# A change to a kernel

A Trainium2 kernel in raw Bass. Each change is traced through the code before it is run; then its result is given, and at the end why.

## The inputs

From the reference program:

~~~python
D_MODEL = 1024
BATCH = 1
SEQ = 1024
DEPTH = 1
D_MIX = D_MODEL
D_SSM = D_MIX // 2
SSM_GROUP = 16
N_SSM_GROUPS = D_SSM // SSM_GROUP
SSM_STATE = 64
N_DIR = 2
DT_MIN = 1e-3
DT_MAX = 1e-1
N_HEADS = 8
QK_NOPE_DIM = 64
QK_ROPE_DIM = 32
V_HEAD_DIM = 64
D_ATTN = N_HEADS * V_HEAD_DIM
Q_LORA_RANK = 256
KV_LORA_RANK = 128
ROPE_THETA = 10000.0
Q_BLOCK = 128
D_IN = D_SSM + Q_LORA_RANK + KV_LORA_RANK + QK_ROPE_DIM
N_EXPERTS = 64
TOP_K = 6
N_EXPERT_GROUPS = 8
TOPK_GROUPS = 4
D_EXPERT = 256
N_SHARED = 1
ROUTED_SCALE = 2.5
EXPERT_BLOCK = 128
DEEPNORM_ALPHA = (2 * DEPTH) ** 0.25
DEEPNORM_BETA = (8 * DEPTH) ** -0.25
LN_EPS = 1e-5
RMS_EPS = 1e-6
kernel_name = "hybrid_s5_mla_moe_deepnorm_encoder"
~~~

The reference program's inputs, by name, type and shape:

~~~text
x: float32 [1, 1024, 1024]
w_in: float32 [1, 1024, 928]
lam_re: float32 [1, 2, 32, 64]
lam_im: float32 [1, 2, 32, 64]
log_dt: float32 [1, 2, 32]
b_re: float32 [1, 2, 32, 64, 16]
b_im: float32 [1, 2, 32, 64, 16]
c_re: float32 [1, 2, 32, 16, 64]
c_im: float32 [1, 2, 32, 16, 64]
d_skip: float32 [1, 512]
w_glu: float32 [1, 512, 512]
b_glu: float32 [1, 512]
q_norm_g: float32 [1, 256]
w_uq: float32 [1, 256, 768]
kv_norm_g: float32 [1, 128]
w_ukv: float32 [1, 128, 1024]
w_o: float32 [1, 1024, 1024]
ln1_g: float32 [1, 1024]
ln1_b: float32 [1, 1024]
w_router: float32 [1, 1024, 64]
router_bias: float32 [1, 64]
we_gate: float32 [1, 64, 1024, 256]
we_up: float32 [1, 64, 1024, 256]
we_down: float32 [1, 64, 256, 1024]
ws_gate: float32 [1, 1024, 256]
ws_up: float32 [1, 1024, 256]
ws_down: float32 [1, 256, 1024]
ln2_g: float32 [1, 1024]
ln2_b: float32 [1, 1024]
~~~

## The kernel

This version passes the check below. Parts that the changes do not touch are left out, as marked.

~~~python
import math
from contextlib import ExitStack
import concourse.bass as bass
from concourse import mybir
f32 = mybir.dt.float32
i32 = mybir.dt.int32
u32 = mybir.dt.uint32
ALU = mybir.AluOpType
ACT = mybir.ActivationFunctionType
AX = mybir.AxisListType
P = 128
D = 1024
SEQ = 1024
T = 8
# ... lines 15 to 19 left out
CH = 16
# ... lines 21 to 23 left out
HEADS = 8
# ... lines 25 to 113 left out
def persistent(nc, ctx, k):
# ... lines 115 to 130 left out
    k.part = const[:, C_PART:C_PART + 1]
# ... lines 132 to 149 left out
def base_phases(nc, dve, k, ch, i, turns):
    sin = base_tables(k)[i][1]
    n = sin.shape[2]
    for d in range(2):
        steps = ((k.chunk[:, 0:FINE], k.chunk[:, ::FINE]), (k.chunkr[:, NC - FINE:], k.chunkr[:, FINE - 1::FINE]))[d][i]
        w = [P, G, n]
        last = nc.vector.tensor_tensor(sin[:, d * G:(d + 1) * G, :], turns[:, d * G:(d + 1) * G].unsqueeze(2).to_broadcast(w),
                                       steps.unsqueeze(1).to_broadcast(w), ALU.mult)
    ch.link(last)
    rounded = k.x[:, 0, 0:2 * G * n].rearrange("p (g n) -> p g n", n=n)
    ch.link(nc.vector.tensor_scalar(rounded, sin, ROUND, -ROUND, ALU.add, ALU.add))
    nc.vector.tensor_tensor(sin, sin, rounded, ALU.subtract).then_inc(k.ph_done, 1)
    dve.wait_ge(k.ph_done, i + 1)
def base_sines(nc, act, k, i):
    cos, sin = base_tables(k)[i]
    act.wait_ge(k.ph_done, i + 1)
    nc.scalar.activation(cos, sin, ACT.Abs).then_inc(k.abs_done, 1)
    act.wait_ge(k.abs_done, i + 1)
    nc.scalar.activation(sin, sin, ACT.Sin, scale=k.sgn2pi)
    nc.scalar.activation(cos, cos, ACT.Sin, scale=-6.2831850, bias=k.half_pi).then_inc(k.base_done, 1)
# ... lines 170 to 192 left out
def project(nc, k, block):
    DG = 2 * G
# ... lines 195 to 197 left out
    with ExitStack() as ctx:
# ... lines 199 to 218 left out
        u_done, u_read, scaled, c_turned, cT_read, own = sem("u_done"), sem("u_read"), sem("scaled"), sem("c_turned"), sem("cT_read"), sem("own")
# ... lines 220 to 229 left out
        prm = sb("prm", [P, 6, DG], f32)
# ... lines 231 to 237 left out
        p_p = p_x[:, 0, 0:4, :].rearrange("p k t -> p (k t)")
# ... lines 239 to 242 left out
        k.u_read, k.c_turned, k.cT_read = u_read, c_turned, cT_read
        @block.sync
        def _(sp):
# ... lines 246 to 272 left out
            for m in range(4):
                sp.wait_ge(u_read, 2 * m + 2)
                sp.dma_start(k.u_d[m * P:(m + 1) * P, :], uT[:, m, :]).then_inc(k.u_out, 16)
        @block.tensor
        def _(pe):
# ... lines 278 to 287 left out
            def turn_c(t):
                pe.wait_ge(scaled, t + 1)
                if t >= 2:
                    pe.wait_ge(cT_read, t - 1)
# ... lines 292 to 311 left out
            for n in range(8):
                m, half = n // 2, n % 2
                if n == 3:
                    pe.wait_ge(par_done, 1)
                    for i in range(6):
                        last = nc.tensor.transpose(p_p[:, i * DG:(i + 1) * DG], par[:, i, :], k.ident[0:DG, 0:DG])
# ... lines 318 to 328 left out
                if n >= 2:
                    pe.wait_ge(u_read, n - 1)
                for kk in range(KD):
                    last = nc.tensor.matmul(p_u[:, n % 2, :], w[:, kk, m * P:(m + 1) * P], xT[:, kk, half * 512:(half + 1) * 512],
                                            start=(kk == 0), stop=(kk == KD - 1))
                last.then_inc(u_done, 1)
            for t in range(T - 2, T):
                turn_c(t)
        @block.scalar
        def _(act):
            for t in range(T):
                act.wait_ge(x_turned, 2 * t + 2)
                nc.scalar.activation(xT[:, 4:8, t * P:(t + 1) * P], p_x[:, t % 2, 4:8, :], ACT.Copy).then_inc(xT_act, 1)
            act.wait_ge(lam_in, 80)
            nc.scalar.activation(dt[:, 1:2], dt[:, 0:1], ACT.Exp).then_inc(dt_done, 1)
            for t in range(T):
                act.wait_ge(c_read, t + 1)
                if t:
                    act.wait_ge(sq_done, 2 * t)
                nc.scalar.activation(sq[:, :], c[:, t, 0:Q_RANK], ACT.Square, accum_out=ssq[:, 0, t:t + 1]).then_inc(sq_done, 1)
                act.wait_ge(sq_done, 2 * t + 1)
                nc.scalar.activation(sq[:, 0:KV_RANK], c[:, t, Q_RANK:Q_RANK + KV_RANK], ACT.Square,
                                     accum_out=ssq[:, 1, t:t + 1]).then_inc(sq_done, 1)
            act.wait_ge(lr_done, 1)
            act.wait_ge(dt_done, 1)
            nc.scalar.activation(mag[:, :], lr[:, :], ACT.Exp, scale=dt[:, 1:2]).then_inc(mag_done, 1)
            act.wait_ge(ang_done, 1)
            nc.scalar.activation(cs[:, :, :], tmp[:, :, :], ACT.Sin).then_inc(cs_done, 1)
            act.wait_ge(ms_done, 1)
            nc.scalar.activation(rms[:, :, :], ms[:, :, :], ACT.Sqrt).then_inc(rms_done, 1)
            for n in range(8):
# ... lines 360 to 367 stand in the diff
            pool.wait_ge(k.base_done, 2)
            tables(nc, Chain(pool, own_t), k, 0)
        @block.vector
        def _(dve):
            ch = Chain(dve, own)
            tt, ts_, stt = nc.vector.tensor_tensor, nc.vector.tensor_scalar, nc.vector.scalar_tensor_tensor
            def keep_c(t):
                dve.wait_ge(c_done, t + 1)
                nc.vector.tensor_copy(c[:, t, 0:NCV], p_c[:, t % 2, 0:NCV]).then_inc(c_read, 1)
            for t in range(T):
                dve.wait_ge(x_turned, 2 * t + 1)
                nc.vector.tensor_copy(xT[:, 0:4, t * P:(t + 1) * P], p_x[:, t % 2, 0:4, :]).then_inc(xT_dve, 1)
                if t:
                    keep_c(t - 1)
            keep_c(T - 1)
            dve.wait_ge(lam_in, 80)
            ts_(lr[:, :], lr[:, :], -1e-4, None, ALU.min).then_inc(lr_done, 1)
            dve.wait_ge(dt_done, 1)
            dve.wait_ge(lr_done, 1)
            ch.link(ts_(th[:, :], li[:, :], dt[:, 1:2], None, ALU.mult))
            ch.link(ts_(turns[:, :], th[:, :], 1.0 / TWO_PI, ROUND, ALU.mult, ALU.add))
            ch.link(ts_(turns[:, :], turns[:, :], -ROUND, None, ALU.add))
            ch.link(stt(th[:, :], turns[:, :], -C1, th[:, :], ALU.mult, ALU.add))
            ch.link(stt(th[:, :], turns[:, :], -C2, th[:, :], ALU.mult, ALU.add))
            ch.link(ts_(th[:, :], th[:, :], PI, -PI, ALU.min, ALU.max))
            nc.vector.tensor_copy(tmp[:, 0, :], th[:, :])
            ch.link(stt(tmp[:, 1, :], th[:, :], -1.0, th[:, :], ALU.mult, ALU.max))
            ts_(tmp[:, 1, :], tmp[:, 1, :], -1.0, math.pi / 2, ALU.mult, ALU.add).then_inc(ang_done, 1)
# ... lines 396 to 436 left out
            dve.wait_ge(par_turned, 1)
            ch.link(nc.vector.tensor_copy(prm[:, :, :], p_p[:, 0:6 * DG].rearrange("p (i g) -> p i g", i=6)))
            dve.sem_inc(prm_kept, 1)
            nc.vector.tensor_copy(k.m8[:, :], prm[:, 5, :])
            dve.wait_ge(b_in, 64)
            wide = [P, DG, CH]
            krb, kib = prm[:, 2, :].unsqueeze(2).to_broadcast(wide), prm[:, 3, :].unsqueeze(2).to_broadcast(wide)
            ch.link(ts_(b2[:, :, :], b2[:, :, :], k.sgn, -1.0, ALU.mult, ALU.mult))
            tt(ba[:, :, :], b1[:, :, :], krb, ALU.mult)
            ch.link(tt(bb[:, :, :], b2[:, :, :], kib, ALU.mult))
            ch.link(tt(k.b1[:, :, :], ba[:, :, :], bb[:, :, :], ALU.add))
            tt(ba[:, :, :], b2[:, :, :], krb, ALU.mult)
            ch.link(tt(bb[:, :, :], b1[:, :, :], kib, ALU.mult))
            ch.link(tt(k.b2[:, :, :], ba[:, :, :], bb[:, :, :], ALU.subtract))
            nc.vector.memset(k.pw[:, 0, :, 0:1], 1.0)
            nc.vector.memset(k.pw[:, 1, :, 0:1], 0.0)
            nc.vector.tensor_copy(k.pw[:, 0, :, 1], prm[:, 0, :])
            ch.link(nc.vector.tensor_copy(k.pw[:, 1, :, 1], prm[:, 1, :]))
            for m in (1, 2, 4):
                w = [P, DG, m]
                re, im = k.pw[:, 0, :, 1:1 + m], k.pw[:, 1, :, 1:1 + m]
                sr, si = k.pw[:, 0, :, m:m + 1].to_broadcast(w), k.pw[:, 1, :, m:m + 1].to_broadcast(w)
                tt(pt[:, 0, :, 0:m], re, sr, ALU.mult)
                tt(pt[:, 1, :, 0:m], im, si, ALU.mult)
                tt(pt[:, 2, :, 0:m], re, si, ALU.mult)
                ch.link(tt(pt[:, 3, :, 0:m], im, sr, ALU.mult))
                tt(k.pw[:, 0, :, 1 + m:1 + 2 * m], pt[:, 0, :, 0:m], pt[:, 1, :, 0:m], ALU.subtract)
# ... lines 464 to 469 stand in the diff
            nc.vector.tensor_copy(k.c2[:, :, :], ci)
            ts_(k.e1[:, :, :], cr, k.sgn, None, ALU.mult)
            dve.wait_ge(g_in, 48)
            for t in range(T):
                cols = slice(t * P, (t + 1) * P)
                dve.wait_ge(c_turned, t + 1)
                nc.vector.tensor_scalar(k.cqT[:, 0, cols], p_c[:, t % 2, 0:P], gq[:, 0:1], None, ALU.mult)
                nc.vector.tensor_scalar(k.cqT[:, 1, cols], p_c[:, t % 2, P:2 * P], gq[:, 1:2], None, ALU.mult)
                nc.vector.tensor_scalar(k.ckvT[:, cols], p_c[:, t % 2, 2 * P:3 * P], gkv[:, 0:1], None, ALU.mult)
# ... lines 479 to 486 stand in the diff
    return nc.scalar.activation(k.glu_a[m], k.glu_a[m], ACT.Sigmoid, scale=GELU * CUBE)
def gelu_product(nc, k, m):
    return nc.vector.tensor_tensor(k.glu_s[m], k.glu_s[m], k.glu_a[m], ALU.mult)
def attend_and_scan(nc, k, block):
    SCALE = DQ ** -0.5
    GB = 4
    NG = 2 * GB
    S = T + 1
    NPAIR = T // 2
    with ExitStack() as ctx:
        sb, ps, sem = makers(nc, ctx, "att", k.held)
        wq, wkv, w_in = k.wq, k.wkv, k.head_in
        qT = sb("qT", [P, 2, SEQ], f32)
        v = sb("v", [P, 2, T, DV], f32)
        nmax = sb("nmax", [P, 2], f32)
        total = sb("total", [P, T], f32)
        rtotal = sb("rtotal", [P, 2, 2], f32)
        pr = sb("pr", [P, 2, SEQ], f32)
        prT = sb("prT", [P, 2, T, P], f32)
        oh = sb("oh", [P, P], f32)
        U = k.ring_a[:, :].rearrange("p (g n) -> p g n", g=G)
        vs = sb("vs", [P, NG, T, CH], f32)
        bs = sb("bs", [P, 2, NG, CH], f32)
        ed = sb("ed", [P, 2, NG, S, CH], f32)
        vsT = sb("vsT", [P, NG, P], f32)
        ysb = sb("ysb", [P, GB, NC], f32)
        ka = sb("ka", [CH, GB, 2 * T - 1, CH], f32)
        kd = sb("kd", [CH, GB, CH], f32)
        kt = sb("kt", [P, GB, T * CH], f32)
        ra = sb("ra", [P, 2, GB, NC], f32)
        cross = sb("cross", [P, GB, S, CH], f32)
        gr = sb("gr", [P, GB, NC], f32)
        gc = sb("gc", [P, NG, NC + 1], f32)
        skip = sb("skip", [P, 4], f32)
        rb = cross[:, :, :, :].rearrange("p g s c -> p (g s c)")[:, 0:GB * NC].rearrange("p (g n) -> p g n", g=GB)
        pool_cross = k.x[:, 0, 0:GB * S * CH].rearrange("p (g s c) -> p g s c", g=GB, s=S)
        p_s = ps("p_s", [P, 2, SEQ])
        p_t = ps("p_t", [P, T, P])
        p_o = ps("p_o", [P, 512])
        p_p = ps("p_p", [P, 512])
        banks = [p_s[:, 0, half * 512:(half + 1) * 512] for half in range(2)]
        quarters = p_p[:, :].rearrange("p (r n) -> p r n", r=GB)
        kT = k.kT
        part_done, part_kept, q_nope = sem("part_done"), sem("part_kept"), sem("q_nope")
        scored, topped, probs, p_turned, pT_kept = sem("scored"), sem("topped"), sem("probs"), sem("p_turned"), sem("pT_kept")
        o_done, oh_kept, o_turned, o_read, own = sem("o_done"), sem("oh_kept"), sem("o_turned"), sem("o_read"), sem("own")
        u_in, y_out, kt_in = [sem(f"u_in{i}") for i in range(2)], sem("y_out"), sem("kt_in")
        vs_done, vs_turned, vsT_kept, ed_done = sem("vs_done"), sem("vs_turned"), sem("vsT_kept"), sem("ed_done")
        k_done, k_kept, ka_done = sem("k_done"), sem("k_kept"), sem("ka_done")
        v_done, v_read, g_done, y_done, y_kept, own_s = sem("v_done"), sem("v_read"), sem("g_done"), sem("y_done"), sem("y_kept"), sem("own_s")
        skip_done, cubed, squared, own_p, yu_in = sem("skip_done"), sem("cubed"), sem("squared"), sem("own_p"), [sem(f"yu_in{m}") for m in range(4)]
        w_glu_in, skip_in = sem("w_glu_in"), sem("skip_in")
# ... lines 539 to 545 stand in the diff
            ch.link(eng.tensor_tensor(other[:, :, 0:n, :], pi.unsqueeze(3).to_broadcast(w), y.unsqueeze(2).to_broadcast(w), ALU.mult))
            return eng.tensor_tensor(out, out, other[:, :, 0:n, :], op)
        def inputs(eng, ch, other, b, d):
            dg = slice(b * GB + d * G, (b + 1) * GB + d * G)
            pw = k.pb[:, :, dg, 1:S] if d == 0 else k.pw[:, :, dg, 0:T]
            combine(eng, ch, vs[:, d * GB:(d + 1) * GB], other, pw[:, 0], pw[:, 1], k.b1[:, dg, :], k.b2[:, dg, :], ALU.add, T).then_inc(vs_done, 1)
            ch.eng.wait_ge(vs_done, b * 2 + d + 1)
        def edge(eng, ch, other, b, d):
            dg, own_rows = slice(b * GB + d * G, (b + 1) * GB + d * G), slice(d * GB, (d + 1) * GB)
            pw = (k.pw, k.pb)[d][:, :, dg, :]
            eng.tensor_copy(bs[:, b % 2, own_rows, :], k.b1[:, dg, :])
            combine(eng, ch, ed[:, b % 2, own_rows], other, pw[:, 0], pw[:, 1], k.e1[:, dg, :], k.c2[:, dg, :], ALU.subtract, S).then_inc(ed_done, 1)
# ... lines 558 to 568 stand in the diff
            sp.sem_inc(y_out, 1)
            uv = k.u_d.rearrange("(g c) (j n) -> j c g n", c=CH, j=T)
            yv = k.ys_d.rearrange("(g c) (j n) -> j c g n", c=CH, j=T)
            sp.wait_ge(k.u_out, 16 * 4)
            sp.wait_ge(k.u_read, 8)
            sp.wait_ge(k.c_turned, T)
            sp.wait_ge(k.cT_read, T)
            for i, (first, end) in enumerate(((0, 2 * GB), (2 * GB, G))):
                for j in range(T):
                    sp.dma_start(U[j * CH:(j + 1) * CH, first:end, :], uv[j][:, first:end, :]).then_inc(u_in[i], 16)
            with sp.Fori(0, HEADS // 2 - 1) as hh:
                for u in range(2):
# ... lines 581 to 593 stand in the diff
            sp.wait_ge(y_out, 16 * T * (HEADS - 2) + 1)
# ... lines 595 to 603 stand in the diff
            sp.wait_ge(skip_in, 16 * 8)
# ... lines 605 to 617 stand in the diff
                if b >= 2:
                    pool.wait_ge(g_done, 2 * (b - 1))
                tables(nc, ch, k, b)
        @block.tensor
        def _(pe):
            def scores(h, u, t):
                for half in range(2):
                    last = nc.tensor.matmul(p_s[:, t % 2, half * 512:(half + 1) * 512], qT[:, u, t * P:(t + 1) * P],
                                            kT[:, u, half * 512:(half + 1) * 512], start=True, stop=True)
                last.then_inc(scored, 1)
            def part(h, u, i, p_p=p_p):
                what = PARTS[i]
                if what == "q":
                    for kk in range(2):
                        last = nc.tensor.matmul(p_p[:, :], wq[:, u, kk, :], k.cqT[:, kk, i * 512:(i + 1) * 512],
                                                start=(kk == 0), stop=(kk == 1))
                elif what == "k":
                    for half in range(2):
                        last = nc.tensor.matmul(p_p[half * NOPE:(half + 1) * NOPE, :], wkv[:, u, 0:NOPE],
                                                k.ckvT[:, half * 512:(half + 1) * 512], start=True, stop=True)
                else:
                    for t in range(T):
                        last = nc.tensor.matmul(p_p[:, t * DV:(t + 1) * DV], k.ckvT[:, t * P:(t + 1) * P], wkv[:, u, NOPE:],
                                                start=True, stop=True)
                last.then_inc(part_done, 1)
            def turn_vs(b, d):
                pe.wait_ge(vs_done, b * 2 + d + 1)
                for r in range(GB):
                    last = nc.tensor.transpose(quarters[:, r, :], vs[:, d * GB + r].rearrange("p j c -> p (j c)"), k.ident)
                last.then_inc(vs_turned, 1)
            def kernels(b, u, d):
                pe.wait_ge(ed_done, b * 2 + 2 - d)
                for r in range(GB):
                    last = nc.tensor.matmul(p_p[QD * r:QD * r + CH, 0:P], bs[:, u, d * GB + r, :],
                                            ed[:, u, d * GB + r, d:d + T, :].rearrange("p j c -> p (j c)"), start=True, stop=True)
                last.then_inc(k_done, 1)
            def effects(b, d):
                pe.wait_ge(u_in[d], 16 * T)
                for r in range(GB):
                    last = nc.tensor.matmul(quarters[:, r, :], vsT[:, d * GB + r, :],
                                            U[:, bass.ds(b * GB + r, 1), :].rearrange("p a n -> p (a n)"), start=True, stop=True)
                last.then_inc(v_done, 1)
            def outputs(b, u):
                pe.wait_ge(kt_in, b * 16 * T + 16 * T)
                pe.wait_ge(g_done, b * 2 + 2)
                for r in range(GB):
                    out = quarters[:, r, :]
                    nc.tensor.matmul(out, kt[:, r, :], U[:, bass.ds(b * GB + r, 1), :].rearrange("p a n -> p (a n)"), start=True, stop=False)
                    for d in range(2):
                        gd = d * GB + r
                        last = nc.tensor.matmul(out, ed[:, u, gd, 1 - d:1 - d + T, :].rearrange("p j c -> p (j c)"), gc[:, gd, d:d + NC],
                                                start=False, stop=(d == 1))
                last.then_inc(y_done, 1)
            def turn_pair(pair):
                pe.wait_ge(oh_kept, pair + 1)
                nc.tensor.transpose(p_o[:, 256:256 + P], oh[:, :], k.ident).then_inc(o_turned, 1)
            def between(hh, u, t, following):
                h = hh * 2 + u
                kept = h * NP + NP
                if t == 0:
                    pe.wait_ge(vsT_kept, h * 2 + 2)
                    effects(h, 0)
                if t == 1:
# ... lines 681 to 718 stand in the diff
                    n, pair = h * T + t, h * NPAIR + t // 2
                    pe.wait_ge(probs, n + 1)
                    if t + 2 < T:
                        scores(h, u, t + 2)
                    elif following:
                        if t + 2 == T:
                            pe.wait_ge(part_kept, h * NP + 2 * NP - 1)
                        scores(h + 1, 1 - u, t + 2 - T)
                    if t and t % 2 == 0:
                        turn_pair(pair - 1)
                    if t % 2:
                        pe.wait_ge(pT_kept, n * 2)
                    for half in range(2):
                        for r in range(4):
                            j = half * 4 + r
                            last = nc.tensor.transpose(p_t[:, j, :], pr[:, t % 2, j * P:(j + 1) * P], k.ident)
                        last.then_inc(p_turned, 1)
                    between(hh, u, t, following)
                    if t % 2:
                        pe.wait_ge(pT_kept, n * 2 + 2)
                        if t == 1:
                            pe.wait_ge(part_kept, h * NP + NP)
                        pe.wait_ge(o_read, pair + 1)
                        for j in range(T):
                            for s in range(2):
# ... lines 744 to 750 stand in the diff
            pe.wait_ge(k.cT_read, 4)
            part(0, 0, 0, banks[0])
            pe.wait_ge(k.cT_read, T)
            part(0, 0, 1, p_p)
            part(0, 0, 2, banks[1])
            part(0, 0, 3, p_o)
            pe.wait_ge(part_kept, NP)
            for t in range(2):
                scores(0, 0, t)
            for d in range(2):
                if d:
                    pe.wait_ge(vsT_kept, d)
                turn_vs(0, d)
            with pe.Fori(0, HEADS // 2 - 1) as hh:
                for u in range(2):
                    head(hh, u, True)
            head(HEADS // 2 - 1, 0, True)
            head(HEADS // 2 - 1, 1, False)
        @block.scalar
        def _(act):
            def keep_part(h, u, i, p_p=p_p):
                what = PARTS[i]
                act.wait_ge(part_done, h * NP + (i + 1))
                if what == "q":
                    nc.scalar.activation(qT[0:NOPE, u, i * 512:(i + 1) * 512], p_p[0:NOPE, :], ACT.Copy, scale=SCALE).then_inc(q_nope, 1)
                elif what == "k":
                    nc.scalar.activation(kT[0:NOPE, u, 0:512], p_p[0:NOPE, :], ACT.Copy)
                    nc.scalar.activation(kT[0:NOPE, u, 512:SEQ], p_p[NOPE:2 * NOPE, :], ACT.Copy).then_inc(part_kept, 1)
                else:
                    nc.scalar.activation(v[:, u].rearrange("p t n -> p (t n)"), p_p[:, :], ACT.Copy).then_inc(part_kept, 1)
# ... lines 781 to 784 left out
            def keep_vsT(b, d):
                act.wait_ge(vs_turned, b * 2 + d + 1)
                nc.scalar.activation(vsT[:, d * GB:(d + 1) * GB, :], quarters, ACT.Copy).then_inc(vsT_kept, 1)
            def keep_kernels(b, d):
                act.wait_ge(k_done, b * 2 + 2 - d)
                for r in range(GB):
                    got = p_p[QD * r:QD * r + CH, 0:P].rearrange("c (l d) -> c l d", d=CH)
                    if d:
                        last = nc.scalar.activation(ka[:, r, 0:T, :], got, ACT.Copy)
                    else:
                        nc.scalar.activation(kd[:, r, :], got[:, 0, :], ACT.Copy)
                        last = nc.scalar.activation(ka[:, r, T:, :], got[:, 1:, :], ACT.Copy)
                last.then_inc(k_kept, 1)
            def keep_outputs(b):
                act.wait_ge(y_out, b * 16 * T + 1)
                act.wait_ge(y_done, b + 1)
                nc.scalar.activation(ysb[:, :, :], quarters, ACT.Copy).then_inc(y_kept, 1)
            def keep_pair(pair):
                act.wait_ge(o_done, pair + 1)
                nc.scalar.activation(oh[:, :], p_o[:, 0:P], ACT.Copy).then_inc(oh_kept, 1)
            def square(m):
                act.wait_ge(skip_done, m + 1)
                nc.scalar.activation(k.glu_a[m], k.glu_s[m], ACT.Square).then_inc(squared, 1)
            def head(hh, u, following):
                h = hh * 2 + u
                for t in range(T):
                    n, pair = h * T + t, h * NPAIR + t // 2
                    if following or t + 1 < T:
                        exponent(n + 1, (t + 1) % T)
# ... lines 814 to 835 stand in the diff
            act.wait_ge(k.cT_read, T)
            for i, bank in enumerate((banks[0], p_p, banks[1], p_o)):
                keep_part(0, 0, i, bank)
            exponent(0, 0)
            for d in range(2):
                keep_vsT(0, d)
            with act.Fori(0, HEADS // 2 - 1) as hh:
                for u in range(2):
                    head(hh, u, True)
            head(HEADS // 2 - 1, 0, True)
            head(HEADS // 2 - 1, 1, False)
            act.wait_ge(cubed, 1)
            gelu_sigmoid(nc, k, 0)
        @block.vector
        def _(dve):
            tt = nc.vector.tensor_tensor
            def keep_rope(h, u, i, p_p=p_p):
                cols = slice(i * 512, (i + 1) * 512)
                dve.wait_ge(q_nope, h * 2 + i + 1)
                nc.vector.scalar_tensor_tensor(qT[NOPE:P, u, cols], p_p[NOPE:P, :], SCALE, k.rope[NOPE:P, cols],
                                               ALU.mult, ALU.mult).then_inc(part_kept, 1)
            def top(n, t):
                dve.wait_ge(scored, n + 1)
                nc.vector.tensor_reduce(nmax[:, t % 2:t % 2 + 1], p_s[:, t % 2, :], AX.X, ALU.max, negate=True).then_inc(topped, 1)
            def finish(ch, h, i):
                dve.wait_ge(o_turned, h * NPAIR + i + 1)
                ch.link(nc.vector.reciprocal(rtotal[:, i % 2, :], total[:, 2 * i:2 * i + 2]))
                for s in range(2):
# ... lines 864 to 869 left out
            def unturn(ch, b, u, d):
# ... lines 871 to 876 left out
                dve.sem_inc(v_read, 1)
                ch.link(tt(ra[:, d], ra[:, d], rb, ALU.subtract))
            def scan(ch, b, d):
                for r in range(GB):
                    decay = k.m8[:, bass.ds(b * GB + d * G + r, 1)].to_broadcast([P, NC])
                    src, out = ra[:, d, r, :], gr[:, r, :]
                    if d:
                        src, out = src[:, ::-1], out[:, ::-1]
                    last = nc.vector.tensor_tensor_scan(out, decay, src, 0.0, ALU.mult, ALU.add)
                ch.link(last)
            def turn(ch, b, u, d):
                own_rows, off = slice(d * GB, (d + 1) * GB), 1 - d
                out = gc[:, own_rows, off:off + NC]
                tt(out, gr[:, :, :], k.cos_t[u][:, own_rows, :], ALU.mult)
                crossed(ch, gr, k.sin_t[u][:, own_rows, :])
                tt(out, out, rb, ALU.add).then_inc(g_done, 1)
                dve.wait_ge(g_done, b * 2 + d + 1)
            def add_kernels(b):
                dve.wait_ge(k_kept, b * 2 + 2)
                tt(ka[:, :, T - 1, :], ka[:, :, T - 1, :], kd[:, :, :], ALU.add).then_inc(ka_done, 1)
            def skipped(m):
                y = k.glu_s[m]
                dve.wait_ge(yu_in[m], 32)
                if m == 0:
                    dve.wait_ge(skip_in, 16 * 8)
                nc.vector.scalar_tensor_tensor(y, k.glu_a[m], skip[:, m:m + 1], y, ALU.mult, ALU.add).then_inc(skip_done, 1)
            def cube(m):
                dve.wait_ge(squared, m + 1)
                gelu_cube(nc, k, m).then_inc(cubed, 1)
            def head(hh, u, following):
                h = hh * 2 + u
# ... lines 908 to 915 stand in the diff
                        unturn(chs, h, u, t)
                    if t and t % 2 == 0:
                        finish(ch, h, t // 2 - 1)
# ... lines 919 to 929 stand in the diff
                    if following and t == 5:
                        turn(chs, h, u, 1)
                    if not following:
                        if t in (4, 5, 6):
                            skipped(t - 4)
                        if t in (6, 7):
                            cube(t - 6)
                finish(ch, h, NPAIR - 1)
                assert ch.n == NPAIR, ch.n
                assert chs.n == STATE_LINKS, chs.n
                if not following:
                    cube(2)
                    skipped(3)
            dve.wait_ge(k.c_turned, T)
            dve.wait_ge(k.u_read, 8)
            dve.wait_ge(k.cT_read, T)
            nc.vector.memset(gc[:, 0:GB, 0:1], 0.0)
            nc.vector.memset(gc[:, GB:NG, NC:NC + 1], 0.0)
# ... lines 948 to 962 stand in the diff
                    head(hh, u, True)
            head(HEADS // 2 - 1, 0, True)
            head(HEADS // 2 - 1, 1, False)
def shared_gate_up(nc, k, n, part, sums):
    half, f = n // KF, n % KF
    for kk in range(KD):
        last = nc.tensor.matmul(sums[:, part * 512:(part + 1) * 512], k.ws_gu[:, kk, part * F + f * P:part * F + (f + 1) * P],
                                k.x1T[:, kk, half * 512:(half + 1) * 512], start=(kk == 0), stop=(kk == KD - 1))
    return last
def load_gate_up(eng, k, slot, expert):
    one = bass.ds(expert, 1)
    for part, w in enumerate((k.we_gate, k.we_up)):
        eng.dma_start(k.moe_gu[slot][:, part, :], w[0].rearrange("e (p k) f -> e p (k f)", k=KD)[one].rearrange("e p w -> (e p) w")).then_inc(k.gu_in[slot], 16)
def load_down(eng, k, slot, expert):
    eng.dma_start(k.moe_dn[slot][:, :], k.we_down[0].rearrange("e (p k) n -> e p (k n)", k=KF)[bass.ds(expert, 1)].rearrange("e p w -> (e p) w")).then_inc(k.dn_in[slot], 16)
def load_expert(eng, k, slot, expert):
    load_gate_up(eng, k, slot, expert)
    load_down(eng, k, slot, expert)
def mix_norm_route(nc, k):
    with ExitStack() as ctx:
        sb, ps, sem = makers(nc, ctx, "mix", k.held)
        w_o = k.mix_w
        w_r = sb("w_r", [P, KD, N_EXPERTS], f32)
        r_bias = sb("r_bias", [P, N_EXPERTS], f32)
        g1 = sb("g1", [P, D], f32)
        b1 = sb("b1", [P, D], f32)
        oT = sb("oT", [P, 2, 4, P], f32)
# ... lines 990 to 1045 left out
        def _(sp):
# ... lines 1047 to 1055 left out
            for part in range(BLOCKS // P):
                sp.dma_start(k.slot_d[part * P * P:(part + 1) * P * P, :].rearrange("(b s) o -> b (s o)", s=P),
# ... lines 1058 to 1096 left out
        def _(pe):
# ... lines 1098 to 1167 left out
            def shared(n, part):
# ... lines 1169 to 1172 left out
                last = shared_gate_up(nc, k, n, part, p_m[:, n % 2, :])
                if part:
# ... lines 1175 to 1193 left out
            for n in range(2, 4):
                for part in range(2):
                    shared(n, part)
# ... lines 1197 to 1248 left out
        def _(dve):
# ... lines 1250 to 1357 left out
            ch.link(nc.vector.tensor_scalar(le[:, :], over_end[:, :], k.part, None, ALU.is_le))
# ... lines 1359 to 1362 left out
            ch.link(nc.vector.scalar_tensor_tensor(where[:, 2:3], where[:, 2:3], -1.0, k.part, ALU.mult, ALU.add))
# ... lines 1364 to 1780 left out
def kernel(**inputs):
# ... lines 1782 to 1786 left out
    for name in _INS:
        a = _np.ascontiguousarray(inputs[name])
# ... lines 1789 to 1797 left out
~~~

## The check

Each version is built for the chip and then run in the instruction-level simulator with its race detector on. The run must end, and the outputs must be finite and agree with the reference within bounds. A version can fail by a data race, a semaphore race, a deadlock, NaN or inf, wrong values, a read of memory that it has not written, or a refusal by the build. The simulator fills memory that was never written with NaN and refuses most reads of bytes that still belong to an earlier tile.

## Change 1, to the kernel above

~~~diff
--- before.py
+++ after.py
@@ -360,8 +360,8 @@
                 m, half = n // 2, n % 2
                 act.wait_ge(u_done, n + 1)
                 nc.scalar.activation(uT[:, m, half * 512:(half + 1) * 512], p_u[:, n % 2, :], ACT.Copy).then_inc(u_read, 1)
-                if n >= 6:
-                    base_sines(nc, act, k, n - 6)
+                if n in (5, 6):
+                    base_sines(nc, act, k, n - 5)
         @block.gpsimd
         def _(pool):
             pool.wait_ge(x_turned, 2 * T)
@@ -464,6 +464,8 @@
                 ch.link(tt(k.pw[:, 1, :, 1 + m:1 + 2 * m], pt[:, 2, :, 0:m], pt[:, 3, :, 0:m], ALU.add))
             for i in range(2):
                 ch.link(nc.vector.tensor_copy(k.pb[:, i, :, :], k.pw[:, i, :, ::-1]))
+            for i in range(2):
+                base_phases(nc, dve, k, ch, i, prm[:, 4, :])
             dve.wait_ge(cm_turned, 1)
             cr = p_x[:, 0].rearrange("p a (g c) -> p (a g) c", c=CH)
             ci = p_x[:, 1].rearrange("p a (g c) -> p (a g) c", c=CH)
@@ -479,8 +481,6 @@
                 for u in range(2):
                     last = nc.vector.tensor_copy(k.kT[NOPE:P, u, cols], p_c[NOPE:P, t % 2, 3 * P:4 * P])
                 last.then_inc(cT_read, 1)
-                if t in (1, 3):
-                    base_phases(nc, dve, k, ch, t // 2, prm[:, 4, :])
 def gelu_cube(nc, k, m):
     return nc.vector.scalar_tensor_tensor(k.glu_a[m], k.glu_a[m], 1.0 / CUBE, k.glu_s[m], ALU.add, ALU.mult)
 def gelu_sigmoid(nc, k, m):
@@ -539,7 +539,7 @@
         PARTS = ("q", "q", "k", "v")
         NP = len(PARTS)
         STATE_LINKS = 2 * 4
-        FIRST = 4
+        FIRST = 2
         def combine(eng, ch, out, other, pr, pi, x, y, op, n):
             w = [P, GB, n, CH]
             eng.tensor_tensor(out, pr.unsqueeze(3).to_broadcast(w), x.unsqueeze(2).to_broadcast(w), ALU.mult)
@@ -558,11 +558,12 @@
             ch.eng.wait_ge(ed_done, b * 2 + 2 - d)
         @block.sync
         def _(sp):
-            def batch(b):
+            def send_kernels(b):
                 sp.wait_ge(ka_done, b + 1)
                 for j in range(T):
                     sp.dma_start(kt[j * CH:(j + 1) * CH, :, :],
                                  ka[:, :, T - 1 - j:2 * T - 1 - j, :].rearrange("c g l d -> c g (l d)")).then_inc(kt_in, 16)
+            def send_outputs(b):
                 sp.wait_ge(y_kept, b + 1)
                 for j in range(T):
                     sp.dma_start(yv[j][:, bass.ds(b * GB, GB), :], ysb[j * CH:(j + 1) * CH, :, :]).then_inc(y_out, 16)
@@ -581,13 +582,15 @@
                     h = hh * 2 + u
                     sp.wait_ge(part_done, h * NP + NP)
                     load_heads(sp, k, h + 2, u)
-                    batch(h)
+                    send_kernels(h)
+                    send_outputs(h)
             sp.dma_start(k.glu_w[:, :, :], k.w_glu[0].rearrange("(k p) n -> p k n", p=P)).then_inc(w_glu_in, 16)
             for m in range(4):
                 rows = slice(m * P, (m + 1) * P)
                 sp.dma_start(skip[:, m:m + 1], k.d_skip[0, rows].rearrange("(p o) -> p o", o=1)).then_inc(skip_in, 16)
                 sp.dma_start(k.glu_b[:, m:m + 1], k.b_glu[0, rows].rearrange("(p o) -> p o", o=1)).then_inc(skip_in, 16)
-            batch(HEADS - 2)
+            send_kernels(HEADS - 2)
+            send_outputs(HEADS - 2)
             sp.wait_ge(k.tab_made, HEADS)
             for m in range(4):
                 sp.dma_start(k.glu_a[m], k.u_d[m * P:(m + 1) * P, :]).then_inc(yu_in[m], 16)
@@ -595,9 +598,10 @@
             sp.wait_ge(g_done, 2 * (HEADS - 1))
             for m in range(2):
                 sp.dma_start(k.glu_s[m], k.ys_d[m * P:(m + 1) * P, :]).then_inc(yu_in[m], 16)
+            send_kernels(HEADS - 1)
             sp.wait_ge(g_done, 2 * HEADS)
             sp.dma_start(k.glu_s[2], k.ys_d[2 * P:3 * P, :]).then_inc(yu_in[2], 16)
-            batch(HEADS - 1)
+            send_outputs(HEADS - 1)
             sp.wait_ge(y_out, 16 * T * HEADS + 1)
             sp.dma_start(k.glu_s[3], k.ys_d[3 * P:4 * P, :]).then_inc(yu_in[3], 16)
             sp.wait_ge(w_glu_in, 16)
@@ -605,13 +609,16 @@
         @block.gpsimd
         def _(pool):
             ch = Chain(pool, own_p)
+            pool.wait_ge(k.u_read, 8)
+            pool.wait_ge(k.cT_read, T)
+            for d in (1, 0):
+                edge(nc.gpsimd, ch, pool_cross, 0, d)
+            pool.wait_ge(vs_done, 2)
             for b in range(1, HEADS):
                 for d in range(2):
                     pool.wait_ge(vs_turned, 2 * (b - 1) + d + 1)
                     inputs(nc.gpsimd, ch, pool_cross, b, d)
-                if b == 1:
-                    pool.wait_ge(ed_done, 2)
-                else:
+                if b >= 2:
                     pool.wait_ge(y_done, b - 1)
                 for d in (1, 0):
                     edge(nc.gpsimd, ch, pool_cross, b, d)
@@ -681,38 +688,39 @@
                     pe.wait_ge(v_read, h * 2 + 1)
                     effects(h, 1)
                 if t == 2:
+                    pe.wait_ge(v_read, h * 2 + 2)
+                    kernels(h, u, 1)
+                if t == 3:
                     pe.wait_ge(k_kept, h * 2 + 1)
                     kernels(h, u, 0)
+                if t == 4 and following:
+                    pe.wait_ge(part_kept, kept + 1)
+                    part(h + 1, 1 - u, 1)
+                if t == 5 and following:
+                    pe.wait_ge(part_kept, kept + 2)
+                    part(h + 1, 1 - u, 2)
+                if t == 5 and not following:
+                    pe.wait_ge(k_kept, h * 2 + 2)
+                    outputs(h, u)
+                if t == 6 and following:
+                    pe.wait_ge(part_kept, kept + NP)
+                    outputs(h, u)
+                if t == 7 and following:
+                    pe.wait_ge(y_kept, h + 1)
+                    turn_vs(h + 1, 0)
+            def behind(hh, u, t, following):
+                h = hh * 2 + u
+                kept = h * NP + NP
                 if t == 3 and following:
                     pe.wait_ge(w_in[1 - u], (hh + u) * 64 + 64)
                     pe.wait_ge(k_kept, h * 2 + 2)
                     part(h + 1, 1 - u, 0)
-                if t == 4 and following:
-                    pe.wait_ge(part_kept, kept + 2)
-                    part(h + 1, 1 - u, 2)
                 if t == 5 and following:
                     pe.wait_ge(part_kept, kept + 3)
                     part(h + 1, 1 - u, 3)
-                if t == 5 and not following:
-                    pe.wait_ge(k_kept, h * 2 + 2)
-                    outputs(h, u)
-                if t == 6 and following:
+                if t == 7 and following:
                     pe.wait_ge(vsT_kept, h * 2 + 3)
-                    outputs(h, u)
-                if t == 7 and following:
-                    pe.wait_ge(y_kept, h + 1)
                     turn_vs(h + 1, 1)
-            def behind(h, u, t, following):
-                kept = h * NP + NP
-                if t == 1:
-                    pe.wait_ge(v_read, h * 2 + 2)
-                    kernels(h, u, 1)
-                if t == 3 and following:
-                    pe.wait_ge(part_kept, kept + 1)
-                    part(h + 1, 1 - u, 1)
-                if t == 5 and following:
-                    pe.wait_ge(part_kept, kept + NP)
-                    turn_vs(h + 1, 0)
             def head(hh, u, following):
                 h = hh * 2 + u
                 for t in range(T):
@@ -744,7 +752,7 @@
                                 last = nc.tensor.matmul(p_o[s * DV:(s + 1) * DV, 0:P], v[:, u, j, :], prT[:, s, j, :],
                                                         start=(j == 0), stop=(j == T - 1))
                         last.then_inc(o_done, 1)
-                        behind(h, u, t, following)
+                        behind(hh, u, t, following)
                 turn_pair(pair)
             pe.wait_ge(w_in[0], 64)
             pe.wait_ge(k.u_read, 8)
@@ -814,22 +822,20 @@
                     for half in range(2):
                         act.wait_ge(p_turned, 2 * n + half + 1)
                         nc.scalar.activation(prT[:, t % 2, 4 * half:4 * half + 4, :], p_t[:, 4 * half:4 * half + 4, :], ACT.Copy).then_inc(pT_kept, 1)
-                    if t == 2:
-                        keep_kernels(h, 0)
-                    if following and t in (3, 4, 5):
-                        keep_part(h + 1, 1 - u, (0, 2, 3)[t - 3])
+                    if t in (2, 3):
+                        keep_kernels(h, 3 - t)
+                    if following and t in (4, 5):
+                        keep_part(h + 1, 1 - u, t - 3)
                     if t == (6 if following else 5):
                         keep_outputs(h)
                     if following and t == 7:
-                        keep_vsT(h + 1, 1)
+                        keep_vsT(h + 1, 0)
                     if t % 2:
                         keep_pair(pair)
-                    if t == 1:
-                        keep_kernels(h, 1)
-                    if following and t == 3:
-                        keep_part(h + 1, 1 - u, 1)
-                    if following and t == 5:
-                        keep_vsT(h + 1, 0)
+                    if following and t in (3, 5):
+                        keep_part(h + 1, 1 - u, 0 if t == 3 else 3)
+                    if following and t == 7:
+                        keep_vsT(h + 1, 1)
                     if not following and t in (5, 6, 7):
                         square(t - 5)
             act.wait_ge(k.c_turned, T)
@@ -908,8 +914,10 @@
                 ch = Chain(dve, own, h * NPAIR)
                 chs = Chain(dve, own_s, h * STATE_LINKS + FIRST)
                 for t in range(T):
-                    if following and t == 4:
-                        keep_rope(h + 1, 1 - u, 1)
+                    if t == 4:
+                        add_kernels(h)
+                        if following:
+                            keep_rope(h + 1, 1 - u, 0)
                     if following or t + 2 < T:
                         top(h * T + (t + 2), (t + 2) % T)
                     if t < 2:
@@ -919,11 +927,10 @@
                     if t == 2:
                         scan(chs, h, 0)
                     if t == 3:
-                        add_kernels(h)
                         turn(chs, h, u, 0)
+                    if t == 4:
                         if following:
-                            keep_rope(h + 1, 1 - u, 0)
-                    if t == 4:
+                            keep_rope(h + 1, 1 - u, 1)
                         scan(chs, h, 1)
                         if not following:
                             turn(chs, h, u, 1)
@@ -948,15 +955,13 @@
             dve.sem_inc(o_read, 1)
             dve.wait_ge(k.u_out, 16 * 4)
             chs = Chain(dve, own_s)
-            inputs(nc.vector, chs, cross, 0, 0)
             dve.wait_ge(k.rope_in, 16)
             keep_rope(0, 0, 0, banks[0])
+            keep_rope(0, 0, 1, p_p)
+            inputs(nc.vector, chs, cross, 0, 0)
+            top(0, 0)
             inputs(nc.vector, chs, cross, 0, 1)
-            keep_rope(0, 0, 1, p_p)
-            for t in range(2):
-                top(t, t)
-            for d in (1, 0):
-                edge(nc.vector, chs, cross, 0, d)
+            top(1, 1)
             assert chs.n == FIRST
             with dve.Fori(0, HEADS // 2 - 1) as hh:
                 for u in range(2):
~~~

### Trace

1. Hunks in order.
 - ACT in `project`: `base_sines` moves from n=6,7 to n=5,6 (`ph_done`, `abs_done`, `base_done`).
 - DVE: both `base_phases` move ahead of `dve.wait_ge(cm_turned, 1)` (scratch `k.x[:,0]`, `k.ph_done`).
 - `FIRST` goes from 4 to 2.
 - SP: `batch` splits into `send_kernels` and `send_outputs`. For batch 7 the kernels go before `g_done` 16.
 - Pool: it makes `edge(…,0,d)` itself (`bs`, `ed`, `pool_cross`, `ed_done`) and then waits `vs_done` 2.
 - PE, ACT: kernels move to t=2,3, parts to t=3,4,5,5, and turns of vs to t=7,7, all in bank `p_p`.
 - DVE: `add_kernels` and `keep_rope(…,0)` move to the front of t=4, and `keep_rope(…,1)` later in t=4. The prologue is reordered and its edges are gone.

2. Can `base_phases` and `base_sines` lock? ACT at n=5 has already raised `u_read` to 6, then waits `ph_done` 1. DVE reaches the phases after `par_turned` (PE, n=3) and `b_in`. The phases need neither `cm_turned` nor any `u_read` above 5 in the printed lines. PE's `turn_c(2)` needs `cT_read` 1, which DVE gives later without needing ACT n≥6. No printed edge closes a cycle. Reads are `prm[:,4,:]`, copied under `ch.link`, and chunk constants.

3. Is `k.x[:,0]` free earlier? DVE passed `keep_c(T-1)`, so `c_done` 8 has passed, which follows the x transposes if their left-out order is the natural one. Phase 1 rewrites `rounded` only after `dve.wait_ge(k.ph_done, i + 1)` for phase 0. Pool's `tables` waits `base_done` 2. Whether another project tile stands in `k.x` is in left-out lines.

4. `base_done` 2 can now precede ACT n=7. Pool's `tables(0)` may then run while PE reads `xT` and `w`. Its outputs are `k.` tables kept across phases. The lines that place them are left out, and no printed alias ties them to `xT` or `w`.

5. Pool's new `edge(0)`. It reads `k.b1, k.e1, k.c2, k.pw, k.pb`. DVE writes them all before its loop whose last copy increments `cT_read`, and `pool.wait_ge(k.cT_read, T)` closes that. The implied `c_turned` 8 comes from DVE's own wait at t=7. `pool_cross` is 4·9·16 = 576 elements. Operands are SBUF tensors, legal on GpSimd. The old code also had Pool write this scratch after `tables(b)`, but here the sequence starts sooner. The last readers by other engines are DVE's phases, closed by `base_done` 2. The end of `tables` is left out.

6. What of project tiles under `bs` and `ed`? `u_read` 8 frees `xT` and `w`, and ends the writes of `uT`; `cT_read` frees `c`. `uT` is still read by `sp.dma_start(k.u_d[...], uT[:, m, :])` until `u_out` 64. DVE waits that before its inputs, while Pool does not wait it before writing `bs` and `ed`. Do they overlap? In `att`, approximate offsets are `vs` 28.6K, `bs` 32.6K, `ed` 33.6–42.6K, `cross` near 58.6K, `gc` from 63K. DVE's memset of `gc` precedes its `u_out` wait, and ACT writes `qT` and `v` with no such wait, so `uT` (16 KiB) seems to avoid those. It may lie under `vs`/`ed`, or under `pr`/`prT`, or under `ysb` through `cross`. The project allocation is left out, so this stays open.

7. Semaphores of the prologue. `ed_done` is now Pool's only: 1 for d=1, 2 for d=0, matching `b*2+2-d`. `vs_done` 1 and 2 are DVE's, and Pool waits for 2 before adding 3, so no mixed increments. DVE links: two inputs, one each in `combine`, give chs.n = 2 = `FIRST`. Pool at b=1 writes slot 1, never used before; at b=2 `y_done` 1 frees slot 0.

8. Prologue order on DVE: ropes 0 and 1, `inputs(0,0)`, `top(0)`, `inputs(0,1)`, `top(1)`. PE waits `part_kept` 4 (two DVE, two ACT), then scores 0 and 1 without vs. So `top(0)` cannot block on the second input. `turn_vs(0,0)` writes `p_p` after `part_kept` 4, so after the rope read.

9. Bank `p_p`, head h=0. t=0 effects 0; t=1 waits `v_read` 1, effects 1; t=2 waits `v_read` 2, kernels 1; t=3 waits `k_kept` 1, kernels 0; behind t=3 waits `k_kept` 2, part 0; t=4 waits `part_kept` 5, part 1; t=5 waits 6, part 2; behind waits 7, part 3; t=6 waits 8, outputs; t=7 waits `y_kept` 1, `turn_vs(1,0)`; behind waits `vsT_kept` 3, `turn_vs(1,1)`. Next t=0 waits `vsT_kept` 4. Every writer follows the previous reader. Head 6 has the same shape (part waits 29 to 32).

10. Does ACT meet these in order? t=2 `keep_kernels(h,1)`, t=3 `keep_kernels(h,0)`, pair, part 0; t=4 part 1; t=5 part 2, pair, part 3; t=6 outputs; t=7 vsT 0, pair, vsT 1. `o_done` precedes `behind` on PE, and `keep_pair` precedes the later keep on ACT. They match.

11. DVE t=4: `add_kernels` waits `k_kept` 2h+2, ACT t=3; rope 0 waits `q_nope`, ACT end of t=3. Neither needs PE t=4. Then `top(6)` needs scores issued before `between(4)`. Part 1 follows `part_kept` from rope 0, ACT keeps it after the prT copies, and DVE's rope 1 waits after `top(6)`. ACT's `exponent` for t=5 used `top(5)` from DVE t=3. No cycle. PE at t=6 waits kept+3, and v may be pending, but `t == 1` waits kept+4 before using it.

12. Outputs at t=6 need `kt_in` and `g_done` 2h+2. `ka_done` comes at DVE t=4 and `turn(…,1)` at t=5, both ahead. `ka` is rewritten by ACT only after `keep_outputs(h)`, hence after `y_done` and `kt_in`. `kt` is refilled after `ka_done` h+2, later still.

13. Last head: SP passes `g_done` 14, loads `glu_s[0,1]`, then `send_kernels(7)` waits `ka_done` 8 from DVE t=4, placed before `skipped(0)`. PE outputs at t=5 need `kt_in` 1024 and `g_done` 16 (DVE t=4). SP then loads `glu_s[2]` for t=6, and `send_outputs(7)` follows ACT t=5. It ends.

14. Pool's order inputs(h+1) after tables(h), gated by `g_done` 2(h-1), feeds the t=7 turns. `vs_turned` for h+1 arrives later than before and delays inputs(h+2), needed at the following t=7.

15. Weighing: every printed chain closes, and no deadlock appears. The riskiest new access is Pool's early write of `bs` and `ed`. `pool.wait_ge(k.u_read, 8)` and `pool.wait_ge(k.cT_read, T)` close it for all but the `uT` stores, whose overlap is not shown. A data race there would be the first failure if any. The forecast leans to a pass.

Verdict before the run: it passes the check (chance of passing: 69 in 100).

### Result

The version passed the check. It also gave the right result on a Trainium2 chip.

## Why change 1 passed

A near version failed with a semaphore race:

~~~text
SemaphoreRace: Pool (I-1033) increments semaphore 164:att_vs_done from 2 to 3 and is not ordered after DVE (I-3125)'s wait for it >= 2, which can be met by DVE (I-3123) (incremented it to 2) and also by this update: on hardware the wait may pass after either.
~~~

From that version to this one:

~~~diff
--- before.py
+++ after.py
@@ -610,7 +610,9 @@
         def _(pool):
             ch = Chain(pool, own_p)
-            pool.wait_ge(vs_done, 1)
+            pool.wait_ge(k.u_read, 8)
+            pool.wait_ge(k.cT_read, T)
             for d in (1, 0):
                 edge(nc.gpsimd, ch, pool_cross, 0, d)
+            pool.wait_ge(vs_done, 2)
             for b in range(1, HEADS):
                 for d in range(2):
~~~

The place most easily broken is `vs_done`. DVE raises it to 1 and 2 in `inputs(nc.vector, chs, cross, 0, 0)` and `(…, 0, 1)`, and each call waits for its own count through `ch.eng.wait_ge(vs_done, b * 2 + d + 1)`. Pool raises it to 3 in `inputs(…, 1, 0)`, which is gated by `vs_turned` 1, and PE gives that after `vs_done` 1 alone.

Before the change, PE's `pe.wait_ge(part_kept, NP)` also carried the second input. `keep_rope(0, 0, 1, p_p)` stood after `inputs(…, 0, 1)` on DVE and gave a needed `part_kept` increment. Change 1 puts that rope before both inputs, so this order is lost.

`pool.wait_ge(vs_done, 2)` restores it: Pool's increment to 3 cannot come before DVE's increment to 2.

The near version had only `pool.wait_ge(vs_done, 1)`. Its message names DVE's wait for >= 2, which DVE (I-3123) or Pool (I-1033) could meet. The rule is the message's: an increment that could also meet a wait must be ordered after that wait or after the increments that the wait counted.

The new first waits, `u_read` 8 and `cT_read` T, replace the order that `vs_done` 1 gave the early edges on their inputs.

The trace in hindsight. The forecast was right. Step 7 decided it with "Pool waits for 2 before adding 3", though it never showed that the moved rope removed the older order, and step 15 ranked the `uT` stores as the riskiest place instead.

Step 6 names two ranges too short to hold the 16384 bytes of `uT` alone: `ysb` through `cross` totals 2048+3840+256+2048+4096+2304 = 14592 bytes, and `vs` through `ed` totals 4096+1024+9216 = 14336. Either range would need a neighbouring tile such as `vsT` or `gr` as well.

Steps 2, 3, 4, 5 and 6 rested in part on left-out lines. The pass finds no race in the simulator from Pool's early `bs` and `ed` writes, the earlier `k.x` scratch or the earlier `tables(0)`.

To carry over. When prologue work is reordered on one engine, check which waits on other engines had carried the moved order. Before a second engine starts incrementing a shared semaphore, confirm that each of its increments that could also meet a wait which does not count it is ordered after that wait or after the increments that the wait counted.
